# A change to a kernel

A Trainium2 kernel in raw Bass. Each change is traced through the code before it is run; then its result is given, and at the end why.

## The inputs

From the reference program:

~~~python
D_MODEL = 1024
BATCH = 1
SEQ = 512
DEPTH = 1
H_A = 8
DQK_A = D_MODEL // 16
DV_A = D_MODEL // 8
QK_A = H_A * DQK_A
V_A = H_A * DV_A
CHUNK = 64
CONV_K = 4
H_B = 8
HD_B = D_MODEL // 8
W_B = H_B * HD_B
QBLK = 128
D_FF = 4 * D_MODEL
EPS = 1e-6
IN_SIZES = (QK_A, QK_A, V_A, V_A, H_A, H_A, W_B, W_B, W_B, D_MODEL, D_MODEL)
IN_COLS = sum(IN_SIZES)
MLA_HEADS = 8
MLA_Q_RANK = 256
MLA_KV_RANK = 128
MLA_NOPE_DIM = 64
MLA_ROPE_DIM = 32
MLA_QK_DIM = MLA_NOPE_DIM + MLA_ROPE_DIM
MLA_V_DIM = 64
MLA_WIDTH = MLA_HEADS * MLA_V_DIM
DSA_HEADS = 8
DSA_KV_HEADS = 2
DSA_HEAD_DIM = 64
DSA_WIDTH = DSA_HEADS * DSA_HEAD_DIM
DSA_ROT_DIM = DSA_HEAD_DIM // 4
IDX_HEADS = 8
IDX_DIM = 32
IDX_ROT_DIM = IDX_DIM // 4
INDEX_TOPK_MAX = 256
ROPE_THETA = 500000.0
Q_BLOCK = 128
NORM_EPS = 1e-6
D_IN = sum(IN_SPLITS)
_drawn_inputs = setup_inputs
def setup_inputs(seed=0):
    out = dict(first_inputs(seed))
    for name, value in second_inputs(seed + 1).items():
        if name != "x":
            out[name + "_2"] = value
    return out
def setup_inputs(seed=0):
    import zlib
    import numpy as np
    out = dict(_drawn_inputs(seed))
    spreads = {}
    factors = {'b_gate': 8.0,
     'sb_q_norm_g': 3.314,
     'sb_k_norm_g': 3.095,
     'norm_gain_2': 8.0,
     'b_merge_2': 41.744,
     'mla_q_norm_2': 8.0,
     'mla_kv_norm_2': 8.0,
     'mla_q_gain_2': 8.0,
     'mla_k_gain_2': 8.0,
     'dsa_q_gain_2': 8.0,
     'dsa_k_gain_2': 8.0}
    for name, (base, spread) in spreads.items():
        noise = np.random.default_rng([zlib.crc32(name.encode()), seed]).standard_normal(out[name].shape)
        drawn = base * np.exp(spread * noise) if base else spread * noise
        out[name] = __import__('jax').numpy.asarray(drawn.astype(out[name].dtype))
    for name, factor in factors.items():
        out[name] = (out[name] * factor).astype(out[name].dtype)
    return out
~~~

## The kernel

This version passes the check below. Parts that the changes do not touch are left out, as marked.

~~~python
from contextlib import ExitStack
import numpy as np
import concourse.bass as bass
from concourse import mybir
F32 = mybir.dt.float32
F32R = mybir.dt.float32r
ALU = mybir.AluOpType
ACT = mybir.ActivationFunctionType
AX = mybir.AxisListType
P = 128
SEQ = 512
TB = SEQ // P
DM = 1024
KT = DM // P
HEADS = 8
FF = 4096
CHUNKS = FF // DM
EPS = 1e-6
# ... lines 19 to 30 left out
TRI = {0: 0, 1: 512, 3: 896, 2: 1024}
TRI_COLS = 1280
QK_M = 96
NOPE = 64
D_D = 64
# ... lines 36 to 60 left out
def program(nc, x_in, wall, gains, head_par, sb_gains, b_if, *rest):
    *block2_in, out = rest
    with ExitStack() as ctx:
        def sb(name, shape, dt=F32):
            return ctx.enter_context(nc.sbuf_tensor(name, shape, dt))
# ... lines 66 to 69 left out
        S = Signals()
        w_raw = sb("w_raw", [P, 2, 4, 512])
        w_hi = sb("w_hi", [P, 2, KT, 512], F32R)
        w_lo = sb("w_lo", [P, 2, KT, 512], F32R)
        h_hi = sb("h_hi", [P, KT, SEQ], F32R)
        h_lo = sb("h_lo", [P, KT, SEQ], F32R)
        ident = sb("ident", [P, P])
        mean = sb("mean", [P, P])
        ones = sb("ones", [P, P])
        ones_r = sb("ones_r", [P, P], F32R)
        eps = sb("eps", [P, 1])
        gain = sb("gain", [P, 3 * KT])
        ss = sb("ss", [P, 3, TB])
        lnv = sb("lnv", [P, 3, TB])
        rstd = sb("rstd", [P, 3, TB])
        K = 1024
        base = (nc.sbuf_base + 31) // 32 * 32
        slab = sb("slab", [P, 90 * 256])
        def at(name, offset, shape, dt=F32):
            return nc.alloc_sbuf_tensor_at(name, shape, dt, offset=base + int(offset))
        y_hi = at("y_hi", 0, [P, KT, SEQ], F32R)
        y_lo = at("y_lo", 16 * K, [P, KT, SEQ], F32R)
        sp_hi = at("sp_hi", 32 * K, [P, TRI_COLS], F32R)
        sp_lo = at("sp_lo", 37 * K, [P, TRI_COLS], F32R)
# ... lines 94 to 105 stand in the diff
        par = sb("par", [P, 7])
# ... lines 107 to 112 stand in the diff
        act_hi = at("act_hi", 0, [P, KT, SEQ], F32R)
        act_lo = at("act_lo", 16 * K, [P, KT, SEQ], F32R)
        relu = at("relu", 32 * K, [P, 2, SEQ])
        relu_sq = at("relu_sq", 36 * K, [P, 2, SEQ])
        (g_i, g_f, g_abs, g_ls, g_F, g_a, g_G, g_m, one_row) = [
            at(f"gate_row{i}", (16 + 2 * i) * K, [HEADS, SEQ]) for i in range(9)]
        g_out = at("g_out", 40 * K, [HEADS, 2, SEQ])
        bif = sb("bif", [HEADS, 2])
        (positions, inv_freq, wide_gains, c_gains, b_merge) = block2_in
        cosine = sb("cosine", [P, TB, N_FREQ])
        sine = sb("sine", [P, TB, N_FREQ])
        c_gain = sb("c_gain", [P, 3])
        merge_bias = sb("merge_bias", [P, 2 * KT])
        c_ss = sb("c_ss", [P, 21, HEADS])
        w_idx = sb("w_idx", [P, TB, HEADS])
        top8 = sb("top8", [P, 3, 8])
        tick = sb("tick", [P, 33])
        mx = sb("mx", [P, 2, TB])
        row_sum = sb("row_sum", [P, 2, TB])
# ... lines 132 to 161 left out
        gain_qa, gain_ka, gain_qb, gain_kb = [at(f"gain_w{i}", (88 * 1024 + 384 * i), [P, d])
                                              for i, d in enumerate((96, 96, 64, 64))]
# ... lines 164 to 169 left out
        x2_d = nc.dram_tensor("x2", [SEQ, DM], F32, kind="Internal").ap()
        gates_d = nc.dram_tensor("gates", [3 * KT, P, SEQ], F32, kind="Internal").ap()
        o_d = nc.dram_tensor("heads_out", [KT, P, SEQ], F32, kind="Internal").ap()
        def bcast(ap, shape):
            return ap.broadcast_to(shape)
# ... lines 175 to 186 left out
            PIECES.append((q_b3[:, t:t + 1], 1, HEADS, D_D))
        P_KB, P_A, P_QB = 8, 9, 17
        LOW = {3: 0, 2: 512, 0: 896, 1: 1024}
        TOPB = {1: 1024, 2: 512, 3: 0}
# ... lines 191 to 197 stand in the diff
        def load_half(g, half, first=False):
            if not first:
                nc.sync.wait_ge(S["w_lo_done"], 2 * g + half - 1)
            nc.sync.dma_start(w_raw[:, half], wall[bass.ds(g, 1), :, 4 * half:4 * half + 4, :]
                              .rearrange("a p k n -> p (a k) n")).then_inc(S[f"w_landed{half}"], 16)
        def split_hi(g, slot, half, first=False, used=None):
# ... lines 204 to 206 left out
            nc.scalar.activation(w_hi[:, slot, 4 * half:4 * half + 4, :], w_raw[:, half], ACT.Copy)\
# ... lines 208 to 214 left out
        def project(g, slot, n, bank, j, tokens=False, act=None, kts=KT, k0=0, first=False, ready=None,
# ... lines 216 to 220 left out
            for k in range(kts):
# ... lines 222 to 229 left out
                for q, (w, a) in enumerate(((w_hi, a_hi), (w_hi, a_lo), (w_lo, a_hi))):
# ... lines 231 to 234 left out
                    mm = nc.tensor.matmul(proj[:, bank, :], lhsT, rhs, start=(k == 0 and q == 0),
                                          stop=(k == kts - 1 and q == 2))
            return mm
        def made(mm):
            mm.then_inc(S["tile_made"], 1)
# ... lines 240 to 243 left out
        def norm_rstd(r, t):
# ... lines 245 to 250 left out
            nc.scalar.activation(rstd[:, r, t:t + 1], lnv[:, r, t:t + 1], ACT.Exp, scale=-0.5).then_inc(S["norm_rstd"], 1)
# ... lines 252 to 259 left out
        def norm_lo(r, k):
            nc.vector.wait_ge(S["norm_hi"], KT * r + k + 1)
            nc.vector.scalar_tensor_tensor(h_lo[:, k], norm_bank(k), gain[:, KT * r + k:KT * r + k + 1],
                                           h_hi[:, k], ALU.mult, ALU.subtract).then_inc(S["norm_lo"], 1)
        def norm_pe(r, tiles_before):
            if tiles_before:
                nc.tensor.wait_ge(S["tile_free"], tiles_before)
            for t in range(TB):
                nc.tensor.wait_ge(S["norm_scaled"], TB * r + t + 1)
                for k in range(KT):
                    mm = nc.tensor.transpose(norm_bank(k)[:, t * P:(t + 1) * P], xs[:, t, k * P:(k + 1) * P], ident[:, :])
                    if t == TB - 1:
                        mm.then_inc(S["norm_turned"], 1)
        pos_b = pos_f[:, :, None].broadcast_to([P, TB, N_FREQ])
        freq_b = freqs[:, None, :].broadcast_to([P, TB, N_FREQ])
        A3, T3, C3 = ang[:, :, :], turns[:, :, :], angles_c[:, :, :]
        ANGLES = [
            (pos_f, lambda v: v.tensor_copy(pos_f[:, :], pos_i[:, :])),
            (ang, lambda v: v.tensor_tensor(A3, pos_b, freq_b, ALU.mult)),
            (turns, lambda v: v.tensor_scalar(T3, A3, 1 / (2 * PI), ROUND, ALU.mult, ALU.add)),
            (turns, lambda v: v.tensor_scalar(T3, T3, ROUND, None, ALU.subtract)),
            (ang, lambda v: v.scalar_tensor_tensor(A3, T3, -TWO_PI_HI, A3, ALU.mult, ALU.add)),
            (ang, lambda v: v.scalar_tensor_tensor(A3, T3, -TWO_PI_LO, A3, ALU.mult, ALU.add)),
            (angles_c, lambda v: v.tensor_scalar(C3, A3, PI / 2, None, ALU.add)),
            (turns, lambda v: v.tensor_scalar(T3, C3, PI, 2 * PI, ALU.is_gt, ALU.mult)),
# ... lines 285 to 303 left out
        def _(pool):
            gp = nc.gpsimd
            for dst, src in ((gain, gains), (hp, head_par), (sbg, sb_gains), (bif, b_if), (c_gain, c_gains), (merge_bias, b_merge),
                             (pos_i, positions), (freqs, inv_freq.broadcast_to([P, N_FREQ]))):
                gp.dma_start(dst[:], src).then_inc(S["par_landed"], 16)
            gp.memset(ident[:, :], 0.0).then_inc(S["c0"], 1)
# ... lines 310 to 315 stand in the diff
                             pattern=[[-1, P]], channel_multiplier=1).then_inc(S["consts"], 1)
            gp.tensor_copy(ones_r[:, :], ones[:, :]).then_inc(S["consts"], 1)
            gp.affine_select(out=tri[:, :], in_=ones[:, :], compare_op=ALU.is_ge, fill=0.0, base=0,
                             pattern=[[-1, P]], channel_multiplier=1).then_inc(S["consts"], 1)
# ... lines 320 to 331 stand in the diff
                for i in range(TB):
                    d = sp[:, TRI[i]:TRI[i] + P]
                    gp.affine_select(out=d, in_=d, compare_op=ALU.is_gt, fill=0.0, base=0,
                                     pattern=[[1, P]], channel_multiplier=-1).then_inc(S["sp_masked"], 1)
                gp.wait_ge(S["p_done"], h + 1)
                for i in range(TB):
                    d = decay[:, TRI[i]:TRI[i] + P]
# ... lines 339 to 341 left out
                for i in range(TB):
                    d = z[:, TRI[i]:TRI[i] + P]
# ... lines 344 to 351 left out
            for i, dst in enumerate((gain_qa, gain_ka, gain_qb, gain_kb)):
                d = dst.shape[1]
                gp.dma_start(dst[:, :], wide_gains[i:i + 1, 0:d].broadcast_to([P, d])).then_inc(S["wide_landed"], 16)
# ... lines 355 to 358 left out
            for t in range(TB):
                gp.wait_ge(S["c_scaled"], P_A + 2 * t + 2)
                gp.tensor_tensor(k_a3[:, t:t + 1], k_a3[:, t:t + 1],
                                 gain_ka[:, None, None, :].broadcast_to([P, 1, HEADS, QK_M]), ALU.mult)\
                    .then_inc(S["ka_gained"], 1)
            for kind, (q, k, v, d) in enumerate(((q_a2, k_a2, v_a2, QK_M), (q_b2, k_b2, v_b2, D_D))):
                for c in range(4):
                    B = 4 * kind + c
# ... lines 367 to 408 left out
                    if B == 6:
                        gp.wait_ge(S["o_landed"], 32)
                        for i in range(4):
                            gp.tensor_tensor(o_all[:, i], o_all[:, i], g_all[:, i], ALU.mult).then_inc(S["o_times_g"], 1)
# ... lines 413 to 426 left out
        def _(act):
            a = nc.scalar
            x_tiles = x_in.rearrange("(t p) d -> p t d", p=P)
            for t in range(TB):
                a.dma_start(x_res[:, t], x_tiles[:, t]).then_inc(S[f"x_first{t}"], 16)
# ... lines 432 to 438 stand in the diff
            for hf in (0, 1):
                split_hi(0, 0, hf, first=True)
            for u in range(2):
                a.activation(mx[:, u, 0:1], eps[:, :], ACT.Copy).then_inc(S[f"o_sb{u}"], 1)
# ... lines 443 to 452 left out
            a.activation(g_abs[:, :], g_f[:, :], ACT.Abs).then_inc(S["rows_act"], 1)
            a.wait_ge(S["rows_act"], 1)
            a.activation(g_abs[:, :], g_abs[:, :], ACT.Exp, scale=-1.0).then_inc(S["rows_act"], 1)
            a.wait_ge(S["rows_act"], 2)
            a.activation(g_abs[:, :], g_abs[:, :], ACT.Ln, bias=1.0).then_inc(S["rows_act"], 1)
# ... lines 458 to 462 left out
            a.activation(g_out[:, 1, :], g_m[:, :], ACT.Exp, scale=-1.0).then_inc(S["rows_act"], 1)
            a.wait_ge(S["rows_stored"], 16)
            with a.Fori(0, HEADS) as h:
# ... lines 466 to 469 left out
                for j, (raw, sq) in enumerate(((q_b, sq_q), (k_b, sq_k))):
                    a.wait_ge(S["tile_made"], n + j + 1)
                    a.wait_ge(S["head_done"], h + 1)
                    a.activation(raw[:, :], proj[:, j], ACT.Copy)
                    a.activation(sq[:, :], proj[:, j], ACT.Square).then_inc(S["tile_free"], 1)
# ... lines 475 to 477 left out
                a.activation(qk_pad[:, 3:3 + SEQ], proj[:, 0], ACT.Copy).then_inc(S["tile_free"], 1)
                for j, sq in enumerate((sq_q, sq_k)):
                    a.wait_ge(S["ssq_made"], 2 * h + j + 1)
                    a.activation(sq[:, :], pa[:, 512 * j:512 * (j + 1)], ACT.Ln, bias=eps[:, 0:1]).then_inc(S["rms_ln"], 1)
                    a.wait_ge(S["rms_ln"], 2 * h + j + 1)
                    a.activation(sq[:, :], sq[:, :], ACT.Exp, scale=-0.5).then_inc(S["rms_b"], 1)
                a.wait_ge(S["tile_made"], n + 4)
                a.activation(v_bT[:, :], proj[:, 1], ACT.Copy).then_inc(S["tile_free"], 1)
                split_hi(ga + 2, 1, 0)
                a.wait_ge(S["z_made"], h + 1)
                a.activation(z[:, :], pa[:, 0:TRI_COLS], ACT.Copy, scale=HD_B ** -0.5).then_inc(S["z_sb"], 1)
                a.wait_ge(S["z_sb"], h + 1)
                a.wait_ge(S["conv"], 4 * h + 4)
                a.activation(sp[:, :], z[:, :], ACT.Abs).then_inc(S["sp_act"], 1)
                a.wait_ge(S["sp_act"], 3 * h + 1)
                a.activation(sp[:, :], sp[:, :], ACT.Exp, scale=-1.0).then_inc(S["sp_act"], 1)
                a.wait_ge(S["sp_act"], 3 * h + 2)
                a.activation(sp[:, :], sp[:, :], ACT.Ln, bias=1.0).then_inc(S["sp_act"], 1)
                a.wait_ge(S["tile_made"], n + 5)
                a.activation(v_aT[:, :], proj[:, 0], ACT.Copy).then_inc(S["tile_free"], 1)
                a.activation(silu[:, :], conv[:, :], ACT.Sigmoid).then_inc(S["silu_sig"], 1)
# ... lines 499 to 505 stand in the diff
                a.wait_ge(S["arg_a"], 4 * h + 4)
                a.activation(decay[:, :], decay[:, :], ACT.Exp).then_inc(S["decay_exp"], 1)
                a.wait_ge(S["tile_made"], n + 7)
                a.activation(gate_a[:, :], proj[:, 0], ACT.Copy).then_inc(S["tile_free"], 1)
# ... lines 510 to 521 stand in the diff
                a.wait_ge(S["tile_made"], n + 8)
                a.activation(gate_b[:, :], proj[:, 1], ACT.Sigmoid, bias=par[:, 6:7]).then_inc(S["tile_free"], 1)
            a.preload_act_table_set("natural_log_exp_and_others")
            for g in range(G_OUT, G_MLP):
# ... lines 526 to 532 left out
            with a.Fori(0, CHUNKS) as c:
                g = G_MLP + 4 * c
                n = T_MLP + 16 * c
                for gg in range(2):
                    split_hi(g + gg + 1, gg % 2, 0)
                    for j in range(4):
# ... lines 539 to 546 left out
                        a.activation(act_hi[:, i], relu[:, i % 2], ACT.Square).then_inc(S["a_hi_done"], 1)
# ... lines 548 to 558 left out
            def evac(n, dst, src=None, wait=None):
                a.wait_ge(S["tile_made"], n + 1)
                a.activation(dst, proj[:, n % 2, 0:512] if src is None else src, ACT.Copy).then_inc(S["tile_free"], 1)
            def split(g):
                for hf in (0, 1):
                    split_hi(g, g % 2, hf)
            def square(p):
# ... lines 566 to 569 left out
                a.activation(o.rearrange("p (t h d) -> p t h d", t=T, h=h), x, ACT.Square).then_inc(S["c_squared"], 1)
            def root(p):
# ... lines 572 to 574 left out
                a.activation(r, r, ACT.Ln, bias=eps[:, 0:1], scale=1.0 / d).then_inc(S["c_ln"], 1)
                a.wait_ge(S["c_ln"], p + 1)
                a.activation(r, r, ACT.Exp, scale=-0.5).then_inc(S["c_root"], 1)
# ... lines 578 to 589 left out
            for m in range(3):
                a.wait_ge(S["c_turned"], m + 1)
                dst = cq_hi[:, m] if m < 2 else ckv_hi[:, 0]
                a.activation(dst, pa[:, 512 * m:512 * (m + 1)], ACT.Copy, scale=c_gain[:, m:m + 1]).then_inc(S["c_hi"], 1)
# ... lines 594 to 600 left out
            for t in range(TB):
# ... lines 602 to 604 left out
                a.activation(q_a2[:, t, 512:768], proj[:, 1, 0:256], ACT.Copy).then_inc(S["tile_free"], 1)
# ... lines 606 to 641 left out
            def head_turns(u, B, d):
                X = (pa, pm)[u]
# ... lines 644 to 652 left out
            def head_pT(u, B):
                X = (pa, pm)[u]
                a.wait_ge(S[f"p_turned{u}"], B + 1)
                a.activation(pT[u][:, :], X[:, 0:TRI_COLS], ACT.Copy).then_inc(S[f"pT_sb{u}"], 1)
            def head_out(u, B):
                X = (pa, pm)[u]
# ... lines 659 to 662 left out
            def gate(c, s, i):
# ... lines 664 to 667 left out
                a.activation(gate_st[:, q], proj[:, q], ACT.Copy).then_inc(S["tile_free"], 1)
# ... lines 669 to 671 left out
            for kind, d in enumerate((QK_M, D_D)):
                with a.Fori(0, 2) as b:
                    for s in range(2):
# ... lines 675 to 691 left out
                        a.dma_start(o_d[bass.ds(B, 1)].rearrange("a p n -> p (a n)"), o_st[:, :]).then_inc(S["o_stored"], 16)
            a.wait_ge(S["tile_free"], T_BR)
            def gated(kind, steps):
                for i in steps:
                    if i < 4:
                        a.wait_ge(S["o_times_g"], 4 * kind + i + 1)
                        a.activation(g_all[:, 4 * kind + i], g_all[:, 4 * kind + i], ACT.Sigmoid).then_inc(S["g_sig"], 1)
                    if i >= 1:
                        a.wait_ge(S["o_gated"], 4 * kind + i)
                        a.activation(h_hi[:, 4 * kind + i - 1], o_all[:, 4 * kind + i - 1], ACT.Copy).then_inc(S["oh_hi"], 1)
# ... lines 702 to 714 left out
            for j in range(KT):
                a.wait_ge(S["merged"], j + 1)
                a.activation(mg_hi[:, j], m_all[:, KT + j], ACT.Copy).then_inc(S["mg_hi"], 1)
# ... lines 718 to 720 left out
        def _(dve):
# ... lines 722 to 735 left out
            for i, (dst, op) in enumerate(ANGLES):
# ... lines 737 to 739 left out
            v.wait_ge(S["rows_act"], 3)
            v.scalar_tensor_tensor(g_ls[:, :], g_f[:, :], 0.0, g_abs[:, :], ALU.min, ALU.subtract).then_inc(S["rows_dve"], 1)
            v.wait_ge(S["rows_dve"], 1)
            v.tensor_tensor_scan(g_F[:, :], one_row[:, :], g_ls[:, :], 0.0, ALU.mult, ALU.add).then_inc(S["rows_dve"], 1)
            v.wait_ge(S["rows_dve"], 2)
            v.tensor_tensor(g_a[:, :], g_i[:, :], g_F[:, :], ALU.subtract).then_inc(S["rows_a"], 1)
            v.wait_ge(S["rows_a"], 1)
            v.tensor_tensor_scan(g_G[:, :], g_a[:, :], g_a[:, :], 0.0, ALU.max, ALU.max).then_inc(S["rows_dve"], 1)
            v.wait_ge(S["rows_dve"], 3)
            v.tensor_tensor(g_m[:, :], g_F[:, :], g_G[:, :], ALU.add).then_inc(S["rows_m"], 1)
# ... lines 750 to 762 stand in the diff
                for j, (raw, r) in enumerate(((q_b, sq_q), (k_b, sq_k))):
# ... lines 764 to 770 stand in the diff
                for j in range(1, 4):
                    v.wait_ge(S["conv"], 4 * h + j)
                    v.scalar_tensor_tensor(conv[:, :], qk_pad[:, j:j + SEQ], par[:, j:j + 1], conv[:, :],
                                           ALU.mult, ALU.add).then_inc(S["conv"], 1)
# ... lines 775 to 781 stand in the diff
                v.wait_ge(S["silu_sig"], h + 1)
                v.tensor_tensor(silu[:, :], silu[:, :], conv[:, :], ALU.mult).then_inc(S["silu_done"], 1)
                v.wait_ge(S["sp_masked"], 4 * h + 4)
                v.tensor_copy(sp_hi[:, :], sp[:, :]).then_inc(S["sp_hi"], 1)
# ... lines 786 to 788 left out
                v.wait_ge(S["s_made"], h + 1)
                v.wait_ge(S["decay_exp"], h + 1)
                v.scalar_tensor_tensor(decay[:, :], pm[:, 0:TRI_COLS], DQK_A ** -0.5, decay[:, :], ALU.mult, ALU.mult)\
# ... lines 792 to 818 stand in the diff
                v.tensor_tensor(y_lo[:, bass.ds(h, 1), :].rearrange("p a n -> p (a n)"), scl[:, :], yh, ALU.subtract)\
                    .then_inc(S["head_done"], 1)
            v.wait_ge(S["head_done"], HEADS + 1)
            v.memset(eps[:, :], EPS).then_inc(S["x_area_free"], 1)
            for g in range(G_OUT, G_MLP):
                for hf in (0, 1):
                    split_lo(g + 1, (g + 1) % 2, hf)
                for t in range(TB):
# ... lines 827 to 831 left out
                    v.tensor_tensor(xx, xx, proj[:, t % 2], ALU.add).then_inc(S["tile_free"], 1)
# ... lines 833 to 836 left out
            with v.Fori(0, CHUNKS) as c:
                g = G_MLP + 4 * c
                n = T_MLP + 16 * c
                for gg in range(2):
                    split_lo(g + gg + 1, gg % 2, 0)
                    for j in range(4):
                        i = 4 * gg + j
                        v.wait_ge(S["tile_free"], n + i + 1)
                        v.tensor_tensor(relu_sq[:, i % 2], relu[:, i % 2], relu[:, i % 2], ALU.mult).then_inc(S["a_sq"], 1)
# ... lines 846 to 850 left out
                for gg in range(2, 4):
                    for hf in (0, 1):
                        split_lo(g + gg + 1, gg % 2, hf)
                    for t in range(TB):
# ... lines 855 to 858 left out
                        v.tensor_tensor(xx, xx, proj[:, t % 2], ALU.add).then_inc(S["tile_free"], 1)
# ... lines 860 to 863 left out
            def norm_sum(p):
                x, T, h, d = PIECES[p]
                v.wait_ge(S["c_squared"], p + 1)
                v.tensor_reduce(c_ss[:, p, 0:T * h], squares[p % 2][:, 0:T * h * d].rearrange("p (r d) -> p r d", d=d),
                                AX.X, ALU.add).then_inc(S["c_summed"], 1)
            def norm_mult(p):
# ... lines 870 to 872 left out
                v.tensor_tensor(x, x, r, ALU.mult).then_inc(S["c_scaled"], 1)
            def norm_gain(p, row):
                x, T, h, d = PIECES[p]
                v.wait_ge(S["c_scaled"], p + 1)
                v.tensor_tensor(x, x, row[:, None, None, :].broadcast_to([P, T, h, d]), ALU.mult).then_inc(S["c_gained"], 1)
            rope_n = [0]
            def rope(x, h, o, half, f0, tiles=slice(0, TB)):
# ... lines 880 to 885 left out
                for dst, xx, w in ((A_, x1, c), (B_, x2, s_), (C_, x2, c), (D_, x1, s_)):
                    v.tensor_tensor(dst, xx, w, ALU.mult).then_inc(S["rope"], 1)
                v.wait_ge(S["rope"], 6 * rope_n[0] + 4)
                v.tensor_tensor(x1, A_, B_, ALU.subtract).then_inc(S["rope"], 1)
                v.tensor_tensor(x2, C_, D_, ALU.add).then_inc(S["rope"], 1)
                rope_n[0] += 1
            def split(g):
                for hf in (0, 1):
                    split_lo(g, g % 2, hf)
# ... lines 895 to 903 left out
            for m in range(3):
                v.wait_ge(S["c_hi"], m + 1)
                dst, hi = (cq_lo[:, m], cq_hi[:, m]) if m < 2 else (ckv_lo[:, 0], ckv_hi[:, 0])
# ... lines 907 to 968 left out
            def head_max(u, B, mask, scale):
                X = (pa, pm)[u]
# ... lines 971 to 977 left out
            def head_norm(u, B):
# ... lines 979 to 981 left out
                for i in range(TB):
                    x = p_sb[u][:, LOW[i]:LOW[i] + P * (i + 1)]
                    v.tensor_scalar(x, x, row_sum[:, u, i:i + 1], None, ALU.mult).then_inc(S[f"p_norm{u}"], 1)
# ... lines 985 to 992 left out
            for kind in range(2):
                scale = (QK_M if kind == 0 else D_D) ** -0.5
# ... lines 995 to 1008 left out
                if kind == 0:
                    v.wait_ge(S["top_out"], 49)
                    v.tensor_copy(idx[:, LOW[0]:LOW[0] + P], causal[:, 384:512]).then_inc(S["mask"], 1)
                    for i in range(1, TB):
                        x = idx[:, LOW[i]:LOW[i] + P * (i + 1)]
                        v.tensor_scalar(x, x, TAKEN / 2, NEG, ALU.is_gt, ALU.mult).then_inc(S["mask"], 1)
                    v.wait_ge(S["mask"], 4)
            def gated(kind):
                for i in range(4 * kind, 4 * kind + 4):
                    v.wait_ge(S["g_sig"], i + 1)
                    v.wait_ge(S["o_times_g"], i + 1)
                    v.tensor_tensor(o_all[:, i], o_all[:, i], g_all[:, i], ALU.mult).then_inc(S["o_gated"], 1)
# ... lines 1021 to 1030 left out
            for j in range(2 * KT):
                n = T_BR + j
                if j == 2:
                    for i in range(4, 8):
                        if i in (4, 7):
                            v.wait_ge(S["o_landed1" if i == 4 else "o_landed2"], 16)
                        v.tensor_tensor(o_all[:, i], o_all[:, i], g_all[:, i], ALU.mult).then_inc(S["o_times_g"], 1)
# ... lines 1038 to 1048 left out
                v.tensor_tensor(m_all[:, j], proj[:, j % 2], m_all[:, j], ALU.mult).then_inc(S["tile_free"], 1)
                if j >= KT:
                    i = j - KT
                    v.wait_ge(S["tile_free"], n + 1)
                    v.tensor_tensor(m_all[:, j], m_all[:, j], m_all[:, i], ALU.add).then_inc(S["merged"], 1)
# ... lines 1054 to 1059 left out
            for j in range(KT):
                n = T_FIN + j
                v.wait_ge(S["tile_free"], n)
                v.wait_ge(S["tile_made"], n + 1)
                xx = x_fin[:, j % 4, 512 * (j // 4):512 * (j // 4 + 1)]
                v.tensor_tensor(xx, xx, proj[:, j % 2], ALU.add).then_inc(S["tile_free"], 1)
# ... lines 1066 to 1080 stand in the diff
                def tile(j):
                    made(project(ga + j // 4, (1 + j // 4) % 2, n + j, j % 2, j % 4))
                def triangle(out_, lhsT, rhs, rows=P):
                    for i in range(TB):
                        mm = t_.matmul(out_[:, TRI[i]:TRI[i] + SEQ - P * i], lhsT[0:rows, P * i:P * (i + 1)],
                                       rhs[0:rows, P * i:], start=True, stop=True)
                    return mm
                def weighted(out_, keys, weights):
                    for i in range(TB):
                        mm = t_.matmul(out_[:, P * i:SEQ], keys(i), weights[:, TRI[i]:TRI[i] + SEQ - P * i],
                                       start=(i == 0), stop=(i == TB - 1))
                    return mm
# ... lines 1093 to 1096 left out
                for j, sq in enumerate((sq_q, sq_k)):
                    t_.wait_ge(S["tile_free"], n + j + 1)
                    t_.matmul(pa[:, 512 * j:512 * (j + 1)], mean[:, :], sq[:, :], start=True, stop=True).then_inc(S["ssq_made"], 1)
                tile(3)
                t_.wait_ge(S["qk_normed"], 2 * h + 2)
# ... lines 1102 to 1107 stand in the diff
                mm.then_inc(S["v_turned"], 1)
                tile(5)
                t_.wait_ge(S["v_sb"], 2 * h + 2)
                t_.wait_ge(S["ka_landed"], 16 * h + 16)
                triangle(pm, k_a, silu, DQK_A).then_inc(S["s_made"], 1)
                tile(6)
                t_.wait_ge(S["sp_lo"], h + 1)
                for i in range(TB):
                    mms = [(tri_r if i2 == i else ones_r, i2, s_) for i2 in range(i, TB - 1) for s_ in (sp_hi, sp_lo)]
                    mms.append((tri if i == TB - 1 else ones, TB - 1, sp))
                    for q, (w, i2, s_) in enumerate(mms):
                        mm = t_.matmul(pa[:, TRI[i] + P * (i2 - i):TRI[i] + SEQ - P * i], w[:, :],
# ... lines 1120 to 1130 stand in the diff
            for g in range(G_OUT, G_MLP):
                for t in range(TB):
                    i = 4 * (g - G_OUT) + t
                    made(project(g, g % 2, T_OUT + i, i % 2, t, tokens=True, act=(y_hi, y_lo),
# ... lines 1135 to 1153 left out
            for m in range(3):
                for t in range(TB):
                    mm = t_.transpose(pa[:, 512 * m + P * t:512 * m + P * (t + 1)], t_c[:, t, P * m:P * (m + 1)], ident[:, :])
                mm.then_inc(S["c_turned"], 1)
            tokens(G_K, T_K, (2, 3))
            t_.wait_ge(S["c_lo"], 3)
            for t in range(TB):
                for q, (act_, kts, k0) in enumerate((((cq_hi, cq_lo), 2, 0), ((cq_hi, cq_lo), 2, 2),
# ... lines 1162 to 1167 left out
            for t in range(TB):
                mm = t_.transpose(pa[:, P * t:P * (t + 1)], t_k[:, t, 0:P], ident[:, :])
            mm.then_inc(S["ki_turned"], 1)
            for g in range(2):
                for t in range(TB):
                    mm = t_.transpose(pm[:, 512 * g + P * t:512 * g + P * (t + 1)], t_k[:, t, P * (g + 2):P * (g + 3)], ident[:, :])
            mm.then_inc(S["qi_turned"], 1)
            tokens(G_Q, T_Q, (1,))
            for h in range(HEADS):
                X = pm if h % 2 else pa
# ... lines 1178 to 1184 left out
                for i in range(TB):
                    mm = t_.matmul(X[:, LOW[i]:LOW[i] + P * (i + 1)], t_c[rows, i, P * g:P * (g + 1)],
                                   t_c[rows, 0:i + 1, 256:384], start=True, stop=True)
                mm.then_inc(S["idx_made"], 1)
# ... lines 1189 to 1191 left out
            def head_turn(u, B, d):
                X = (pa, pm)[u]
# ... lines 1194 to 1196 left out
                for w, st in enumerate((q_st[u], k_st[u])):
                    for t in range(TB):
                        mm = t_.transpose(X[0:d, 512 * w + P * t:512 * w + P * (t + 1)], st[:, t, 0:d], ident[:, :])
                mm.then_inc(S[f"qk_turned{u}"], 1)
            def head_scores(u, B, d):
                X = (pa, pm)[u]
                t_.wait_ge(S[f"qk_sb{u}"], 2 * B + 2)
                for i in range(TB):
                    mm = t_.matmul(X[:, LOW[i]:LOW[i] + P * (i + 1)], qT[u][0:d, P * i:P * (i + 1)],
                                   kT[u][0:d, 0:P * (i + 1)], start=True, stop=True)
                mm.then_inc(S[f"scores{u}"], 1)
            def head_pT(u, B):
                X = (pa, pm)[u]
                t_.wait_ge(S[f"p_norm{u}"], 4 * B + 4)
                for j in range(TB):
                    for i in range(j, TB):
                        o = TRI[j] + P * (i - j)
                        mm = t_.transpose(X[:, o:o + P], p_sb[u][:, LOW[i] + P * j:LOW[i] + P * (j + 1)], ident[:, :])
                mm.then_inc(S[f"p_turned{u}"], 1)
            def head_pv(u, B):
                X = (pa, pm)[u]
                t_.wait_ge(S[f"pT_sb{u}"], B + 1)
                t_.wait_ge(S[f"v_staged{u}"], 2 * B + 2)
                for i in range(TB):
                    mm = t_.matmul(X[:, P * i:SEQ], v_st[u][:, i, :], pT[u][:, TRI[i]:TRI[i] + SEQ - P * i],
# ... lines 1222 to 1251 left out
def lay_out(v):
# ... lines 1253 to 1256 left out
    q_a, k_a, v_a, o_a, i_a, f_a, q_b, k_b, v_b, g_a, g_b = np.split(k_tiles(one["w_in"]), np.cumsum(sizes)[:-1], axis=2)
# ... lines 1258 to 1278 left out
    (c_q, c_kv, k_pe, gate_a, q_b, k_b, v_b, gate_b, q_i, k_i, w_i, m_a, m_b) = np.split(
        k_tiles(one["w_in_2"]), np.cumsum(sizes)[:-1], axis=2)
# ... lines 1281 to 1322 left out
~~~

## The check

Each version is built for the chip and then run in the instruction-level simulator with its race detector on. The run must end, and the outputs must be finite and agree with the reference within bounds. A version can fail by a data race, a semaphore race, a deadlock, NaN or inf, wrong values, a read of memory that it has not written, or a refusal by the build. The simulator fills memory that was never written with NaN and refuses most reads of bytes that still belong to an earlier tile.

## Change 1, to the kernel above

~~~diff
--- before.py
+++ after.py
@@ -94,12 +94,12 @@
         z = at("z", 42 * K, [P, TRI_COLS])
         sp = at("sp", 47 * K, [P, TRI_COLS])
         decay = at("decay", 52 * K, [P, TRI_COLS])
-        bc = at("bc", 57 * K, [P, 2, SEQ])
-        names = "q_b k_b sq_q sq_k conv silu k_a v_bT v_aT v_b v_a gate_a gate_b".split()
-        (q_b, k_b, sq_q, sq_k, conv, silu, k_a, v_bT, v_aT, v_b, v_a, gate_a, gate_b) = [
+        bc = at("bc", 57 * K, [P, SEQ])
+        names = "q_b k_b sq_q sq_k conv silu k_a v_bT v_aT v_b gate_o gate_a gate_b".split()
+        (q_b, k_b, sq_q, sq_k, conv, silu, k_a, v_bT, v_aT, v_b, gate_o, gate_a, gate_b) = [
             at(n, (61 + 2 * i) * K, [P, SEQ]) for i, n in enumerate(names)]
-        gate_o = at("gate_o", 87 * K + 128, [P, SEQ])
-        den, num2, scl = sq_q, sq_k, silu
+        v_a = at("v_a", 87 * K, [P, TB, P + 1])
+        y_tok, scl = sq_k, silu
         qk_pad = at("qk_pad", 47 * K, [P, 3 + SEQ])
         tri_r = sb("tri_r", [P, P], F32R)
         tri = at("tri", 89.25 * K, [P, P])
@@ -107,6 +107,9 @@
         hp = sb("hp", [P, HEADS, 7])
         col = sb("col", [P, TB])
         a_col = sb("a_col", [P, TB, HEADS])
+        e_col = sb("e_col", [P, TB, HEADS])
+        tok = sb("tok", [P, 4, TB])
+        floor = sb("floor", [P, TB])
         sbg = sb("sbg", [P, 2])
         x_res = at("x_res", 61 * K, [P, TB, DM])
         xs = at("xs", 44 * K, [P, TB, DM])
@@ -191,7 +194,8 @@
         proj = ctx.enter_context(nc.psum_tensor("proj", [P, 2, 512], F32))
         pa = ctx.enter_context(nc.psum_tensor("pa", [P, 3 * 512], F32))
         pm = ctx.enter_context(nc.psum_tensor("pm", [P, 3 * 512], F32))
-        rows_d = nc.dram_tensor("gate_rows", [HEADS, 2, SEQ], F32, kind="Internal").ap()
+        rows_d = nc.dram_tensor("gate_rows", [HEADS, SEQ], F32, kind="Internal").ap()
+        by_tok = pm[:, 0:1024].rearrange("p (b n) -> p b n", b=2)[:, :, 0:2 * (P + 1)].rearrange("p b (q n) -> p b q n", q=2)
         block = ctx.enter_context(nc.Block())
         def tiles_by(g):
             return 2 + 4 * g
@@ -310,6 +314,7 @@
             gp.memset(ones[:, :], 1.0).then_inc(S["c0"], 1)
             gp.memset(mean[:, :], 1.0 / P).then_inc(S["consts"], 1)
             gp.memset(eps[:, :], EPS).then_inc(S["consts"], 1)
+            gp.memset(v_a[:, :, P:P + 1], 1.0).then_inc(S["consts"], 1)
             gp.memset(one_row[:, :], 1.0).then_inc(S["consts"], 1)
             gp.wait_ge(S["c0"], 2)
             gp.affine_select(out=ident[:, :], in_=ident[:, :], compare_op=ALU.not_equal, fill=1.0, base=0,
@@ -320,12 +325,12 @@
             gp.affine_select(out=tri_r[:, :], in_=ones[:, :], compare_op=ALU.is_ge, fill=0.0, base=0,
                              pattern=[[-1, P]], channel_multiplier=1).then_inc(S["consts"], 1)
             gp.wait_ge(S["rows_ready"], 1)
-            gp.dma_start(rows_d, g_out[:, :, :]).then_inc(S["rows_stored"], 16)
+            gp.dma_start(rows_d, g_out[:, 0, :]).then_inc(S["rows_stored"], 16)
             gp.wait_ge(S["rows_stored"], 16)
             for h in range(HEADS):
                 if h:
                     gp.wait_ge(S["head_done"], h + 1)
-                gp.dma_start(bc[:, :, :], rows_d[bass.ds(h, 1)].broadcast_to([P, 2, SEQ])).then_inc(S["bc_landed"], 16)
+                gp.dma_start(bc[:, :], rows_d[bass.ds(h, 1)].broadcast_to([P, SEQ])).then_inc(S["bc_landed"], 16)
                 gp.wait_ge(S["silu_done"], h + 1)
                 gp.dma_start(k_a[0:DQK_A, :], silu[DQK_A:P, :]).then_inc(S["ka_landed"], 16)
                 gp.wait_ge(S["sp_done"], h + 1)
@@ -432,7 +437,7 @@
             for i, name in enumerate(("o_stored", "gates_stored0", "gates_stored1")):
                 a.dma_start(tick[:, 24 + 3 * i:27 + 3 * i], c_gains).then_inc(S[name], 16)
             a.preload_act_table_set("natural_log_exp_and_others")
-            a.wait_ge(S["consts"], 7)
+            a.wait_ge(S["consts"], 8)
             for t in range(TB):
                 a.wait_ge(S[f"x_first{t}"], 16)
                 norm_rstd(0, t)
@@ -499,7 +504,7 @@
                 a.preload_act_table_set("natural_log_exp_and_others")
                 a.wait_ge(S["v_turned"], h + 1)
                 a.activation(v_b[:, :], pm[:, 0:512], ACT.Copy).then_inc(S["v_sb"], 1)
-                a.activation(v_a[:, :], pm[:, 512:1024], ACT.Copy).then_inc(S["v_sb"], 1)
+                a.activation(v_a[:, :, 0:P], pm[:, 512:1024].rearrange("p (t n) -> p t n", t=TB), ACT.Copy).then_inc(S["v_sb"], 1)
                 split_hi(ga + 2, 1, 1)
                 a.wait_ge(S["tile_made"], n + 6)
                 a.activation(gate_o[:, :], proj[:, 1], ACT.Copy).then_inc(S["tile_free"], 1)
@@ -510,12 +515,13 @@
                 a.wait_ge(S["arg_b_masked"], 4 * h + 4)
                 a.activation(z[:, :], z[:, :], ACT.Exp).then_inc(S["a_b"], 1)
                 a.wait_ge(S["num_made"], h + 1)
-                a.activation(num2[:, :], pm[:, 0:512], ACT.Square).then_inc(S["num_sq"], 1)
-                a.activation(den[:, :], pm[:, 512:1024], ACT.Abs).then_inc(S["den_abs"], 1)
+                for t in range(TB):
+                    a.activation(y_tok[:, P * t:P * (t + 1)], by_tok[:, t // 2, t % 2, 0:P], ACT.Square,
+                                 accum_out=tok[:, 2, t:t + 1]).then_inc(S["num_sq"], 1)
                 a.wait_ge(S["var_a"], h + 1)
-                a.activation(scl[:, :], scl[:, :], ACT.Ln).then_inc(S["var_ln"], 1)
+                a.activation(tok[:, 3], tok[:, 3], ACT.Ln, scale=1.0 / P).then_inc(S["var_ln"], 1)
                 a.wait_ge(S["var_ln"], h + 1)
-                a.activation(scl[:, :], scl[:, :], ACT.Exp, scale=-0.5).then_inc(S["rms_a"], 1)
+                a.activation(tok[:, 3], tok[:, 3], ACT.Exp, scale=-0.5).then_inc(S["rms_a"], 1)
                 a.wait_ge(S["tile_free"], n + 7)
                 a.activation(gate_o[:, :], gate_o[:, :], ACT.Sigmoid).then_inc(S["gate_sig"], 1)
                 a.activation(gate_a[:, :], gate_a[:, :], ACT.Sigmoid, bias=par[:, 5:6]).then_inc(S["gate_sig"], 1)
@@ -750,13 +756,16 @@
             v.wait_ge(S["rows_act"], 4)
             v.tensor_scalar(g_out[:, 0, :], g_G[:, :], -1.0, None, ALU.mult).then_inc(S["rows_ready"], 1)
             v.wait_ge(S["a_turned"], 1)
-            v.tensor_copy(a_col[:, :, :], pm[:, 0:TB * HEADS].rearrange("p (t h) -> p t h", h=HEADS)).then_inc(S["a_col"], 1)
-            v.wait_ge(S["a_col"], 1)
+            for i, dst in enumerate((a_col, e_col)):
+                v.tensor_copy(dst[:, :, :], pm[:, TB * HEADS * i:TB * HEADS * (i + 1)].rearrange("p (t h) -> p t h", h=HEADS))\
+                    .then_inc(S["a_col"], 1)
+            v.wait_ge(S["a_col"], 2)
             with v.Fori(0, HEADS) as h:
                 ga = G_HEADS + 2 * h
                 v.wait_ge(S["head_done"], h + 1)
                 v.tensor_copy(par[:, :], hp[:, bass.ds(h, 1), :].rearrange("p a n -> p (a n)")).then_inc(S["par_head"], 1)
                 v.tensor_copy(col[:, :], a_col[:, :, bass.ds(h, 1)].rearrange("p t a -> p (t a)")).then_inc(S["par_head"], 1)
+                v.tensor_copy(floor[:, :], e_col[:, :, bass.ds(h, 1)].rearrange("p t a -> p (t a)")).then_inc(S["par_head"], 1)
                 v.memset(qk_pad[:, 0:3], 0.0).then_inc(S["pad_zero"], 1)
                 split_lo(ga + 1, 0, 0)
                 split_lo(ga + 1, 0, 1)
@@ -764,7 +773,7 @@
                     v.wait_ge(S["rms_b"], 2 * h + j + 1)
                     v.scalar_tensor_tensor(raw[:, :], raw[:, :], sbg[:, j:j + 1], r[:, :], ALU.mult, ALU.mult)\
                         .then_inc(S["qk_normed"], 1)
-                v.wait_ge(S["par_head"], 2 * h + 2)
+                v.wait_ge(S["par_head"], 3 * h + 3)
                 v.wait_ge(S["pad_zero"], h + 2)
                 v.wait_ge(S["tile_free"], T_HEADS + 8 * h + 3)
                 v.tensor_scalar(conv[:, :], qk_pad[:, 0:SEQ], par[:, 0:1], None, ALU.mult).then_inc(S["conv"], 1)
@@ -775,7 +784,7 @@
                 split_lo(ga + 2, 1, 0)
                 v.wait_ge(S["bc_landed"], 16 * h + 16)
                 for i in range(TB):
-                    v.tensor_scalar(decay[:, TRI[i]:TRI[i] + SEQ - P * i], bc[:, 0, P * i:], col[:, i:i + 1], 0.0,
+                    v.tensor_scalar(decay[:, TRI[i]:TRI[i] + SEQ - P * i], bc[:, P * i:], col[:, i:i + 1], 0.0,
                                     ALU.add, ALU.min).then_inc(S["arg_a"], 1)
                 v.wait_ge(S["sp_act"], 3 * h + 3)
                 v.scalar_tensor_tensor(sp[:, :], z[:, :], 0.0, sp[:, :], ALU.max, ALU.add).then_inc(S["sp_done"], 1)
@@ -792,27 +801,34 @@
                     .then_inc(S["p_done"], 1)
                 v.wait_ge(S["c_made"], h + 1)
                 v.tensor_tensor(z[:, :], z[:, :], pa[:, 0:TRI_COLS], ALU.subtract).then_inc(S["arg_b_done"], 1)
-                v.wait_ge(S["den_abs"], h + 1)
-                v.tensor_tensor(den[:, :], den[:, :], bc[:, 1, :], ALU.max).then_inc(S["den_dve"], 1)
-                v.wait_ge(S["den_dve"], 2 * h + 1)
-                v.tensor_tensor(den[:, :], den[:, :], den[:, :], ALU.mult).then_inc(S["den_dve"], 1)
-                v.wait_ge(S["den_dve"], 2 * h + 2)
-                v.wait_ge(S["num_ssq"], h + 1)
-                v.scalar_tensor_tensor(scl[:, :], den[:, :], EPS, pm[:, 1024:1536], ALU.mult, ALU.add).then_inc(S["var_a"], 1)
+                v.wait_ge(S["num_sq"], 4 * h + 4)
+                for i, (sign, least) in enumerate(((-1.0, floor[:, :]), (1.0, tok[:, 0]))):
+                    if i:
+                        v.wait_ge(S["den_dve"], 3 * h + 1)
+                    v.scalar_tensor_tensor(tok[:, 0].rearrange("p (b q) -> p b q", b=2), by_tok[:, :, :, P], sign,
+                                           least.rearrange("p (b q) -> p b q", b=2), ALU.mult, ALU.max)\
+                        .then_inc(S["den_dve"], 1)
+                v.wait_ge(S["den_dve"], 3 * h + 2)
+                v.scalar_tensor_tensor(tok[:, 1], tok[:, 0], EPS * P, tok[:, 0], ALU.mult, ALU.mult).then_inc(S["den_dve"], 1)
+                v.wait_ge(S["den_dve"], 3 * h + 3)
+                v.tensor_tensor(tok[:, 3], tok[:, 1], tok[:, 2], ALU.add).then_inc(S["var_a"], 1)
                 v.wait_ge(S["rms_a"], h + 1)
-                v.scalar_tensor_tensor(scl[:, :], pm[:, 0:512], par[:, 4:5], scl[:, :], ALU.mult, ALU.mult).then_inc(S["y"], 1)
+                v.tensor_tensor(y_tok[:, :].rearrange("p (b q n) -> p b q n", b=2, q=2), by_tok[:, :, :, 0:P],
+                                tok[:, 3].rearrange("p (b q) -> p b q", b=2)[:, :, :, None].broadcast_to([P, 2, 2, P]),
+                                ALU.mult).then_inc(S["y_tok"], 1)
+                v.wait_ge(S["y_turned"], h + 1)
                 v.wait_ge(S["gate_sig"], 2 * h + 1)
-                v.wait_ge(S["y"], 5 * h + 1)
-                v.tensor_tensor(scl[:, :], scl[:, :], gate_o[:, :], ALU.mult).then_inc(S["y"], 1)
+                v.scalar_tensor_tensor(scl[:, :], pm[:, 1024:1536], par[:, 4:5], gate_o[:, :], ALU.mult, ALU.mult)\
+                    .then_inc(S["y"], 1)
                 v.wait_ge(S["gate_sig"], 2 * h + 2)
-                v.wait_ge(S["y"], 5 * h + 2)
+                v.wait_ge(S["y"], 4 * h + 1)
                 v.tensor_tensor(scl[:, :], scl[:, :], gate_a[:, :], ALU.mult).then_inc(S["y"], 1)
                 v.wait_ge(S["pv_b_made"], h + 1)
                 v.wait_ge(S["tile_free"], T_HEADS + 8 * h + 8)
                 v.tensor_tensor(gate_b[:, :], pa[:, 0:512], gate_b[:, :], ALU.mult).then_inc(S["y"], 1)
-                v.wait_ge(S["y"], 5 * h + 4)
+                v.wait_ge(S["y"], 4 * h + 3)
                 v.tensor_tensor(scl[:, :], scl[:, :], gate_b[:, :], ALU.add).then_inc(S["y"], 1)
-                v.wait_ge(S["y"], 5 * h + 5)
+                v.wait_ge(S["y"], 4 * h + 4)
                 yh = y_hi[:, bass.ds(h, 1), :].rearrange("p a n -> p (a n)")
                 v.tensor_copy(yh, scl[:, :]).then_inc(S["y_hi"], 1)
                 v.wait_ge(S["y_hi"], h + 1)
@@ -1066,15 +1082,18 @@
         @block.tensor
         def _(pe):
             t_ = nc.tensor
-            t_.wait_ge(S["consts"], 7)
+            t_.wait_ge(S["consts"], 8)
             norm_pe(0, 0)
             for j in (0, 1):
                 made(project(G_GATES, 0, j, j, j, first=True, ready=("norm_lo", 0) if j == 0 else None))
             t_.wait_ge(S["rows_a"], 1)
             for t in range(TB):
-                mm = t_.transpose(pm[:, HEADS * t:HEADS * (t + 1)], g_a[:, t * P:(t + 1) * P], ident[0:HEADS, 0:HEADS])
+                t_.transpose(pm[:, HEADS * t:HEADS * (t + 1)], g_a[:, t * P:(t + 1) * P], ident[0:HEADS, 0:HEADS])
+            t_.wait_ge(S["rows_act"], 4)
+            for t in range(TB):
+                mm = t_.transpose(pm[:, HEADS * (TB + t):HEADS * (TB + t + 1)], g_out[:, 1, t * P:(t + 1) * P],
+                                  ident[0:HEADS, 0:HEADS])
             mm.then_inc(S["a_turned"], 1)
-            t_.wait_ge(S["a_col"], 1)
             with t_.Fori(0, HEADS) as h:
                 n = T_HEADS + 8 * h
                 ga = G_HEADS + 2 * h
@@ -1102,6 +1121,7 @@
                 triangle(pa, k_b, q_b).then_inc(S["z_made"], 1)
                 tile(4)
                 t_.wait_ge(S["tile_free"], n + 5)
+                t_.wait_ge(S["a_col"], 2)
                 for m, vT in enumerate((v_bT, v_aT)):
                     for i in range(TB):
                         mm = t_.transpose(pm[:, 512 * m + P * i:512 * m + P * (i + 1)], vT[:, P * i:P * (i + 1)], ident[:, :])
@@ -1120,11 +1140,17 @@
                                        s_[:, TRI[i2]:TRI[i2] + SEQ - P * i2], start=(q == 0), stop=(q == len(mms) - 1))
                 mm.then_inc(S["c_made"], 1)
                 t_.wait_ge(S["p_masked"], 4 * h + 4)
-                weighted(pm[:, 0:512], lambda i: v_a[:, P * i:P * (i + 1)], decay)
-                weighted(pm[:, 512:1024], lambda i: ones[:, :], decay).then_inc(S["num_made"], 1)
+                for t in range(TB):
+                    for i in range(t + 1):
+                        o = TRI[i] + P * (t - i)
+                        mm = t_.matmul(by_tok[:, t // 2, t % 2, :], decay[:, o:o + P], v_a[:, i, :],
+                                       start=(i == 0), stop=(i == t))
+                mm.then_inc(S["num_made"], 1)
                 tile(7)
-                t_.wait_ge(S["num_sq"], h + 1)
-                t_.matmul(pm[:, 1024:1536], mean[:, :], num2[:, :], start=True, stop=True).then_inc(S["num_ssq"], 1)
+                t_.wait_ge(S["y_tok"], h + 1)
+                for t in range(TB):
+                    mm = t_.transpose(pm[:, 1024 + P * t:1024 + P * (t + 1)], y_tok[:, P * t:P * (t + 1)], ident[:, :])
+                mm.then_inc(S["y_turned"], 1)
                 t_.wait_ge(S["a_b"], h + 1)
                 weighted(pa[:, 0:512], lambda i: v_b[:, P * i:P * (i + 1)], z).then_inc(S["pv_b_made"], 1)
             t_.wait_ge(S["head_done"], HEADS)
~~~

### Trace

1. The hunks, in order.
- Allocation: `bc` shrinks to [P, SEQ]; `gate_o` takes slot 10 (81K); `v_a` becomes [P, 4, 129] at 87K; `y_tok` aliases `sq_k`, `scl` aliases `silu`.
- New tensors `e_col`, `tok`, `floor`.
- `rows_d` is [HEADS, SEQ]; `by_tok` views `pm` banks 0 and 1.
- Pool: a memset of `v_a[:, :, 128]` on `consts`.
- Pool: the `rows_d` store and the `bc` load carry row 0 only.
- ACT: `consts` wait 7 to 8.
- ACT: the `v_a` copy goes to columns 0:128.
- ACT: four Squares with `accum_out`; Ln and Exp on `tok[:, 3]`.
- DVE: two `a_col` copies and a `floor` copy.
- DVE: `par_head` counts 3 a head.
- DVE: `bc` index.
- DVE: new denominator chain, `y_tok`; `y` counts 4 a head.
- PE: `consts` 8, four more transposes, `a_col` wait removed before the loop.
- PE: `a_col` wait 2 inside the loop.
- PE: token-major matmuls into `by_tok`, transposes into `pm[:, 1024:1536]`.

2. Layout in bytes. `v_a` is 4 × 129 × 4 = 2064 bytes, from 89088 to 91152. `tri` starts at 89.25K = 91392, so the two are disjoint. `gate_b` is slot 12, 85K to 87K, and `gate_o` covers 81K to 83K. `x_res` covers 61K to 77K and `xs` 44K to 60K, so neither touches the ones column at 89600, 90116, 90632 and 91148. `gain_qa` to `gain_kb` (90112 to 91520) overlap `v_a`; the waits before that DMA (lines 344 to 351) are left out. New `sb` space is 128 + 64 + 16 bytes before padding.

3. `consts`. Increments are `mean`, `eps`, `v_a`, `one_row`, `ident`, `ones_r`, `tri`, `tri_r`: eight, and ACT and PE wait for 8. Does DVE wait on `consts` with the old number? Lines 722 to 735 are left out, and the diff alters no such wait. DVE's scan of `one_row` follows `rows_act` 3, which ACT raises after its own wait for 8, so that read is ordered regardless.

4. Gate transposes. `g_out[:, 1]` is written by ACT's fourth printed `rows_act` increment, and PE waits `rows_act` 4. The outputs are `pm` columns 32 to 63. `a_turned` sits on the last one, and the Trainium skill's TensorE page says matmuls start and end in program order, so it covers all eight. DVE copies columns 0:32 to `a_col` and 32:64 to `e_col`, raising `a_col` to 2, and waits for 2. `e_col[p, t, h]` is row 1 of head h at token 128t + p, which matches the token-major `by_tok`.

5. The moved `a_col` wait. Does PE write `pm` before `a_col` 2? In the printed loop the `tile` calls write `proj`, and the ssq matmuls and the first triangle write `pa`. The first printed `pm` write is the v transposes, directly behind `t_.wait_ge(S["a_col"], 2)`. `g_out` at 40K overlaps `sp_lo` and `z`. ACT writes `z` after `z_made`, which PE raises after those transposes, so PE's new read is done by then.

6. `by_tok` groups. Tile t = 0, 1, 2, 3 lands at columns 0, 129, 512, 641, each 129 wide and inside one bank. Offsets `o`: t=0 gives 0; t=1 gives 128, 512; t=3 gives 384, 768, 1152, 896. Each is the block for key tile i and query tile t. Two groups share a bank. The Trainium skill's PSUM page warns that a start clears the written-bits of the whole bank but not the data. Group t=0 has stopped before t=1 starts, so nothing accumulates later onto cleared bits. The banks last held scores read by the `decay` multiply; `p_masked` follows Pool's wait on `p_done`, which orders the overwrite.

7. ACT and DVE on banks 0 and 1. ACT's Squares wait `num_made` and raise `num_sq` to 4, 16 at h=3 and 32 at h=7. DVE waits `4 * h + 4` before its first `by_tok` read, so the engines do not overlap there. The next head's v transposes follow `y_tok` h + 1 in PE order. In the same head `pm[:, 1024:1536]` is written after `y_tok`, long after `p_done`.

8. Neighbours on ACT. The Squares write disjoint `y_tok` columns and disjoint `tok[:, 2, t]`. Is `sq_k` free? DVE last reads it in `qk_normed`, which PE waits for before `num_made`. Does `accum_out` start from zero for each instruction, given that `tok` is not written earlier? The Trainium skill does not say, and the call has no printed precedent, so this stays open.

9. DVE chain. `den_dve` goes 1, 2, 3 at h=0 and 22, 23, 24 at h=7, with waits at 3h+1, 3h+2 and 3h+3 before each dependent read. The result is max(den, max(−den, floor)), the old max(|den|, floor). `floor` is covered by `par_head` 3h + 3. Each instruction has one PSUM input, all fp32. `tok[:, 3]` passes DVE, `var_a`, Ln, `var_ln`, Exp, `rms_a`, DVE.

10. Values. (EPS·128·den² + Σnum²)/128 is the old EPS·den² + mean(num²). After the transpose the channels are on partitions, so `par[:, 4:5]` applies as before.

11. Removed waits: `den_abs`, `num_ssq`, PE's `num_sq` wait and one `y` wait. `scl` is now first written after `y_turned`; PE read `silu` at `s_made` and waited `ka_landed` earlier, so both readers are done. `y` counts 1 to 4 at h=0 with waits 1, 3, 4, and 29, 31, 32 at h=7. DVE's `y_tok` write follows `num_sq` and PE reads it after `y_tok`. The next head's Square into `sq_k` waits `head_done`.

12. `pm` bank 2 across heads. DVE reads it for `y` 4h+1. The next write is `triangle(pm, ...)` of head h+1, columns 1024:1280. PE's ssq matmul waits `tile_free` n+1, raised by ACT after `head_done` h+2, which DVE raises at the end of head h. The same chain orders `v_a`: ACT rewrites it after `head_done`, and PE reads it after `v_sb` 2h + 2.

13. Operand legality. The moving operand `v_a[:, i, :]` is fp32 with 129 columns, under the 512 limit, and every start is 4-byte aligned. Outputs at columns 129 and 641 start at byte 516 of their bank, an odd word. The Trainium skill does not say that fp32 outputs need an even start or width, so the build's reaction cannot be traced. The four-dimensional broadcast `tensor_tensor` takes its partitions from dim 0 only.

14. Weighing. No printed line gives a fault certain on every schedule. The open points, by order met: a refusal of the 129-wide matmul or of `accum_out` at build; an unseen DVE `consts` wait at 7; an accumulator that does not restart. The riskiest new access is DVE's read of `by_tok` beside ACT's Squares in the same banks, closed by `v.wait_ge(S["num_sq"], 4 * h + 4)`. The forecast is a pass.

Verdict before the run: it passes the check (chance of passing: 70 in 100).

### Result

The version passed the check.

## Why change 1 passed

A near version failed with a data race:

~~~text
PsumBankConflict: PSUM bank conflict (core 0): Activation READ(pm) and the earlier DVE READ(pm) both use PSUM bank 5, partitions 0-31, and nothing orders them: the earlier instruction is DVE instruction #64 and engine Activation is only synchronized with DVE instructions through #62.
[cut]
~~~

From that version to this one:

~~~diff
--- before.py
+++ after.py
@@ -802,5 +802,5 @@
                 v.wait_ge(S["c_made"], h + 1)
                 v.tensor_tensor(z[:, :], z[:, :], pa[:, 0:TRI_COLS], ALU.subtract).then_inc(S["arg_b_done"], 1)
-                v.wait_ge(S["num_made"], h + 1)
+                v.wait_ge(S["num_sq"], 4 * h + 4)
                 for i, (sign, least) in enumerate(((-1.0, floor[:, :]), (1.0, tok[:, 0]))):
                     if i:
@@ -812,5 +812,4 @@
                 v.scalar_tensor_tensor(tok[:, 1], tok[:, 0], EPS * P, tok[:, 0], ALU.mult, ALU.mult).then_inc(S["den_dve"], 1)
                 v.wait_ge(S["den_dve"], 3 * h + 3)
-                v.wait_ge(S["num_sq"], 4 * h + 4)
                 v.tensor_tensor(tok[:, 3], tok[:, 1], tok[:, 2], ALU.add).then_inc(S["var_a"], 1)
                 v.wait_ge(S["rms_a"], h + 1)
~~~

The most exposed place is `by_tok`, a view of `pm[:, 0:1024]`. The change gives it two readers on different engines: ACT's four Squares of `by_tok[:, t // 2, t % 2, 0:P]` and DVE, whose first two reads are of `by_tok[:, :, :, P]`. The columns of these reads are disjoint; the banks are the same.

The rule comes from the Trainium skill's PSUM page: two engines on one bank and quadrant collide, read against read and disjoint columns included, so they are ordered by bank. The message applies the same rule.

In the near version DVE waited only on `num_made`, which also releases the Squares, and `num_sq` was awaited later, before the add into `tok[:, 3]`. That ordered the data in `tok[:, 2]` but not the banks. The message names an Activation READ(pm) and an earlier DVE READ(pm) in bank 5, with ACT synchronized only through #62 of DVE. The pair is likely one of the two Squares of that bank (t = 0 or 1) and one of the two denominator reads as #64, since the message does not print the instructions; bank 5 is the first bank of `pm` if `proj` and `pa` take 2 and 3 banks in order.

Here `v.wait_ge(S["num_sq"], 4 * h + 4)` stands before DVE's first read. Each Square increments `num_sq`, so all four have completed, and `num_made` is implied. ACT's next `pm` read follows `v_turned`, which PE raises after waiting on `y_tok`.

The trace in hindsight. Step 7 decided it: it counted `num_sq` to 4, 16 and 32 and found DVE's wait ahead of its first `by_tok` read. Step 14 named that line. One sentence of step 9 is false: "Each instruction has one PSUM input" holds for the two denominator reads but not for the instructions that write `tok[:, 1]` and `tok[:, 3]`, which read SBUF alone; at most one PSUM input each still holds, so nothing follows from it. In step 2 the range 90112 to 91520 does overlap `v_a`, but `gain_kb` itself (91264 to 91520) starts past the end of `v_a` at 91152. The other steps hold against the printed lines.

The pass settles, for the build and the simulator, step 13's doubt on the 129-wide matmul at odd word offsets, step 8's doubt on `accum_out` restarting, and step 3's unseen DVE `consts` wait. On the chip these are not run.

Left-out lines carried parts of step 2 (the waits that order the overlap of `gain_qa` to `gain_qb` with `v_a`), step 3, step 4 (the count of `rows_act`), step 5 (`pm` writes before the moved wait) and step 6 (the source of `p_masked`).

To carry over. When a change makes ACT and DVE both read one PSUM result, check that one engine waits for the other's completion before its first access to the bank. A shared wait on the producing matmul does not order them, even for reads of disjoint columns.
